# A change to a kernel

A Trainium2 kernel in raw Bass. Each change is traced through the code before it is run; then its result is given, and at the end why.

## The inputs

From the reference program:

~~~python
D_MODEL = 1024
BATCH = 1
SEQ = 512
DEPTH = 1
D_MIX = D_MODEL
HEAD_DIM = 64
RWKV_WIDTH = D_MIX // 2
SB_WIDTH = D_MIX - RWKV_WIDTH
RWKV_HEADS = RWKV_WIDTH // HEAD_DIM
SB_HEADS = SB_WIDTH // HEAD_DIM
DECAY_LORA = 64
ICLR_LORA = 64
SHIFT_COLS = 3 * RWKV_WIDTH + DECAY_LORA + ICLR_LORA
RWKV_COLS = SHIFT_COLS + RWKV_WIDTH
SB_COLS = 4 * SB_WIDTH
IN_COLS = RWKV_COLS + SB_COLS
Q_BLOCK = 128
NORM_EPS = 1e-6
GN_EPS = 64e-5
N_MIXERS = 4
CHUNK = 64
CONV_K = 5
PLE_DIM = 256
GDN_QK_HEADS = 8
GDN_V_HEADS = 16
GDN_HEAD_DIM = 128
GDN_KEY_WIDTH = GDN_QK_HEADS * GDN_HEAD_DIM
GDN_VAL_WIDTH = GDN_V_HEADS * GDN_HEAD_DIM
GDN_CONV_CH = 2 * GDN_KEY_WIDTH + GDN_VAL_WIDTH
GDN_IN = GDN_CONV_CH + GDN_VAL_WIDTH + 4 * GDN_V_HEADS
M2_D_INNER = 2 * D_MODEL
M2_HEAD_DIM = 64
M2_HEADS = M2_D_INNER // M2_HEAD_DIM
M2_GROUPS = 4
M2_HEADS_PER_GROUP = M2_HEADS // M2_GROUPS
M2_STATE = 128
M2_CONV_CH = M2_D_INNER + 2 * M2_GROUPS * M2_STATE
HG_EXPAND = 128
GLA_HEADS = 4
def setup_inputs(seed=0):
    out = dict(first_inputs(seed))
    for name, value in second_inputs(seed + 1).items():
        if name != "x":
            out[name + "_2"] = value
    return out
def setup_inputs(seed=0):
    import zlib
    import numpy as np
    out = dict(_drawn_inputs(seed))
    spreads = {}
    factors = {'decay_w2': 3.48,
     'k_k': 6.434,
     'k_a': 4.229,
     'rwkv_ln_w': 4.797,
     'rwkv_ln_b': 7.968,
     'sb_norm_g': 4.571,
     'gdn_norm_w_2': 5.218,
     'moe_b_group_2': 140.477,
     'moe_b_router_2': 18.805}
    for name, (base, spread) in spreads.items():
        noise = np.random.default_rng([zlib.crc32(name.encode()), seed]).standard_normal(out[name].shape)
        drawn = base * np.exp(spread * noise) if base else spread * noise
        out[name] = jnp.asarray(drawn.astype(out[name].dtype))
    for name, factor in factors.items():
        out[name] = (out[name] * factor).astype(out[name].dtype)
    return out
~~~

## The kernel

This version passes the check below. Parts that the changes do not touch are left out, as marked.

~~~python
from contextlib import ExitStack
import math
import numpy as np
import concourse.bass as bass
from concourse import mybir
F32 = mybir.dt.float32
U8 = mybir.dt.uint8
U32 = mybir.dt.uint32
I32 = mybir.dt.int32
ALU = mybir.AluOpType
ACT = mybir.ActivationFunctionType
X_AXIS = mybir.AxisListType.X
P = 128
SEQ, D = 512, 1024
NT = SEQ // P
ND = D // P
HD = 64
# ... lines 18 to 29 left out
LEVELS = 7
CLAMP = 80.0
LNCLAMP = 44.0
class Steps:
# ... lines 34 to 38 left out
    def step(self, name=None):
        self.k += 1
        if name is not None:
            self.names[name] = self.k
        n, self.owed = 1 + self.owed, 0
        return self.sem, self.unit * n
    def skip(self, name):
        self.k += 1
        self.names[name] = self.k
        self.owed += 1
# ... lines 49 to 55 left out
    def at(self, name, i=None):
        if "steps" in self.names or "per iteration" in self.names:
            return self.sem, self.value(self.names[name], i)
        return self.sem, self.value(self.names.get(name, 1), i)
# ... lines 60 to 77 left out
def build(nc, a, out, book):
# ... lines 79 to 89 left out
    ident = sb("ident", [P, P])
# ... lines 91 to 96 left out
    quad = sb("quad", [P, LEVELS - 1, 4, HD], U8)
# ... lines 98 to 106 left out
    ps = ctx.enter_context(nc.psum_tensor("ps", [P, 8, 512], F32))
# ... lines 108 to 175 left out
    def _(act):
        act.preload_act_table_set("natural_log_exp_and_others")
        for name, at, n in PARAMS:
# ... lines 179 to 185 left out
        act.wait_ge(*su_dve.at("c clamped"))
# ... lines 187 to 202 left out
    def _(pool):
# ... lines 204 to 211 left out
        keep(ident[:], GE[:], [[1, P]], ALU.is_ge, 0, -1)
        pool.nop().then_inc(*su_pool.step("ident"))
# ... lines 214 to 221 left out
        for e in range(2):
            er = slice(e * HD, e * HD + HD)
            link(pool.tensor_copy(identc[er, :], ident[er, er]))
        for lv in range(LEVELS - 1):
# ... lines 226 to 245 left out
    def _(pe):
        pe.wait_ge(*su_pool.at("ident"))
        pe.wait_ge(par_in, 16 * (len(PARAMS) + 4))
        pe.transpose(ps[:, 0, 0:61], prm[0:61, :], ident[0:61, 0:61])
        for h in range(2):
            pe.transpose(ps[:, 0, P + 80 * h:P + 80 * h + 80], cnv[0:80, h, :], ident[0:80, 0:80])\
# ... lines 252 to 261 left out
        for k in range(ND):
            for t in range(NT):
                mm = pe.transpose(ps[:, k, t * P:(t + 1) * P], xs[:, t, k * P:(k + 1) * P], ident[:])
# ... lines 265 to 267 left out
    def _(dve):
# ... lines 269 to 274 left out
        link(dve.tensor_scalar(ct[:, 0, :], par[:, PAR_C:PAR_C + 8], -CLAMP, None, ALU.max), "c clamped")
# ... lines 276 to 319 left out
    sig = take(2, SEQ)
# ... lines 321 to 340 left out
    Tc = take(2, NT, HD)
    TTc = take(2, NT, HD)
    Vc = take(2, NT, HD)
    HALF = (slice(0, HD), slice(HD, P))
# ... lines 345 to 367 left out
    rw_pe, rw_dve, rw_act, rw_pool = steps("rwkv_products"), steps("rwkv_vector"), steps("rwkv_scalar"), steps("rwkv_pool")
    lora_in, rw0_in, rw_in = sem("lora_in"), sem("rwkv_first_weights_in"), steps("rwkv_weights_in", 16)
    rw2_in = steps("rwkv_second_factors_in", 16)
    sb0_in, sb_in = sem("stick_first_weights_in"), steps("stick_weights_in", 16)
# ... lines 372 to 382 left out
    def _(sp):
# ... lines 384 to 392 left out
        sb_in.credit(sp)
        sp.wait_ge(*lo_pe.end())
        def body(n, last):
            for s in (rw_in, rw2_in, sb_in):
# ... lines 397 to 413 left out
            for j in range(4):
                sp.dma_start(wsb[:, :, j, :], w_in[:, :, bass.ds(n * -P + (sb_last - P + j * RW), P)]).then_inc(*sb_in.step("in"))
            sb_in.close()
        pairs_loop(sp, body)
    @runs("tensor")
    def _(pe):
        after(pe, SETUP)
        pe.wait_ge(lora_in, 16)
        for k in range(ND):
            mm = pe.matmul(ps[:, 0, :], wlora[:, k, :], hT[:, k, :], start=(k == 0), stop=(k == ND - 1))
        mm.then_inc(*lo_pe.step("z"))
        pe.wait_ge(rw0_in, 64)
        for j in range(4):
            for k in range(ND):
                mm = pe.matmul(ps[:, 1 + j, :], wq[:, k, j, :], hT[:, k, :], start=(k == 0), stop=(k == ND - 1))
            mm.then_inc(*lo_pe.step(f"proj {j}"))
        pe.wait_ge(sb0_in, 64)
        for j in range(2):
            for k in range(ND):
                mm = pe.matmul(ps[:, 5 + j, :], wsb[:, k, j, :], hT[:, k, :], start=(k == 0), stop=(k == ND - 1))
            mm.then_inc(*lo_pe.step(f"sb {j}"))
        lo_pe.close()
        NEXT = [(wsb, 0, "sb q"), (wsb, 1, "sb k"), (wq, 0, "proj 0"), (wq, 1, "proj 1"), (wq, 2, "proj 2"), (wq, 3, "projected")]
        KEPT = ["sb q", "sb k", "raw 0", "raw 1"]
        def next_products(n, lo, hi):
            for s in range(lo, hi):
                i, k = s // ND, s % ND
                w, j, name = NEXT[i]
                if k == 0 and i >= 2:
                    pe.wait_ge(*rw_act.at(KEPT[i - 2], n))
# ... lines 444 to 450 stand in the diff
            pe.wait_ge(*lo_act.end())
            pe.wait_ge(*lo_dve.end())
            pe.wait_ge(*lo_pool.end())
            pe.wait_ge(*rw_act.at("sb k", n - 1))
            for j in range(NT):
                for h in range(2):
                    r = slice(h * HD, h * HD + HD)
                    pe.matmul(ZP[h][:, OFF[j]:OFF[j] + WID[j]], qk[r, 1, j * P:(j + 1) * P], qk[r, 0, j * P:SEQ], start=(j < 3), stop=False)
            for h in range(2):
                for j in range(NT):
                    mm = pe.matmul(ZP[h][:, OFF[j]:OFF[j] + P], ident[:], NEG[:], start=False, stop=(j != 1))
                mm.then_inc(*rw_pe.step(f"sb z {h}"))
            pe.wait_ge(*rw_dve.at("var eps", n - 1))
            pe.wait_ge(*rw_act.at("raw 3", n - 1))
            pe.wait_ge(*rw2_in.at("in", n))
            for j in range(2):
# ... lines 467 to 473 stand in the diff
            pe.wait_ge(*rw_act.at("kk^2", n))
            pe.matmul(ps[:, 6, :], pairs[:], tmp2[:, 0, :], start=True, stop=True).then_inc(*rw_pe.step("kk sums"))
            def remainders(h):
                pe.wait_ge(*rw_dve.at(f"sb sp {h}", n))
                for j in range(NT):
                    o = OFF[j]
                    mm = pe.matmul(ZP[h][:, o:o + WID[j]], NGE2[:], spl[h][:, o:o + WID[j]], start=False, stop=(j == NT - 1),
                                   skip_group_check=True)
                    for i in range(j + 1, NT):
                        mm = pe.matmul(ZP[h][:, o + (i - j) * P:o + WID[j]], NON[:], spl[h][:, OFF[i]:OFF[i] + WID[i]],
                                       start=False, stop=(i == NT - 1), skip_group_check=True)
                mm.then_inc(*rw_pe.step(f"sb R {h}"))
            remainders(0)
            pe.wait_ge(*rw_act.at("sb g", n))
            for t in range(NT):
                for k in range(ND):
                    mm = pe.matmul(ps[:, 7, t * P:(t + 1) * P], hT[:, k, t * P:(t + 1) * P], wsb[:, k, 2, :],
                                   start=(k == 0), stop=(k == ND - 1))
            mm.then_inc(*rw_pe.step("sb v"))
            remainders(1)
            pe.wait_ge(*rw_dve.at("rkr", n))
            pe.matmul(ps[:, 6, :], pairs[:], tmp2[:, 1, :], start=True, stop=True).then_inc(*rw_pe.step("bonus sums"))
            pe.wait_ge(*rw_dve.at("factors", n))
            pe.wait_ge(*rw_pool.at("factors", n))
            pe.wait_ge(*rw_act.at("sb v", n))
            for c in range(NT):
                cs = slice(c * P, c * P + P)
                if c == 1:
                    pe.wait_ge(*rw_dve.at("bonus", n))
                if c >= 2:
                    pe.wait_ge(*rw_act.at(f"tok {c - 2}", n))
                for j, src in enumerate((BK[:, 0, cs], BK[:, 1, cs], rkv[:, 2, cs])):
                    mm = pe.transpose(ps[:, 7 - c % 2, j * P:(j + 1) * P], src, ident[:])
                mm.then_inc(*rw_pe.step(f"tok {c}"))
            pe.wait_ge(*rw_act.at("sb weights 1", n))
            for c in range(NT):
                cs = slice(c * P, c * P + P)
                if c >= 2:
                    pe.wait_ge(*rw_dve.at(f"Q 1 {c - 2}", n))
                for part in range(2):
                    for h in range(2):
                        r = slice(h * HD, h * HD + HD)
                        ar = AR[r, c, :, :].rearrange("p j t -> p (j t)")
                        mm = pe.matmul(ps[:, 2 * (c % 2) + h, 256 * part:256 * part + 256], BK[r, part, cs], ar, start=True, stop=True)
                        if part:
                            mm.then_inc(*rw_pe.step(f"Q {h} {c}"))
                for h in range(2):
                    r = slice(h * HD, h * HD + HD)
                    mm = pe.matmul(ps[:, 4 + h, cs], AR[r, c, 0, :], BK[r, 0, cs], start=True, stop=True)
                    if c == NT - 1:
                        mm.then_inc(*rw_pe.step(f"A {h}"))
# ... lines 525 to 535 stand in the diff
                        r = slice(h * HD, h * HD + HD)
# ... lines 537 to 542 stand in the diff
                    pe.wait_ge(*rw_dve.at(f"T {h} {lv - 1}", n))
                    pe.nop().then_inc(admitted, 1)
                    for c in range(NT):
                        if top:
                            mm = pe.matmul(ps[HALF[0], 1 + 3 * h, c * HD:(c + 1) * HD], N_[HALF[1], h, c, HALF[0]], TTc[HALF[1], h, c, :], start=True, stop=True)
                        else:
# ... lines 549 to 555 stand in the diff
                        mm.then_inc(*rw_pe.step("sb O"))
# ... lines 557 to 580 stand in the diff
                for h in range(2):
                    r = slice(h * HD, h * HD + HD)
                    pe.matmul(ps[:, 4 * h, 0:HD], AR[r, c, 0, :], S0[r, :], start=True, stop=False)
                    mm = pe.matmul(ps[:, 4 * h, 0:HD], Q[:, h, c, 2, :], tok[:, c, 2, r], start=False, stop=True)
# ... lines 585 to 591 stand in the diff
                    r = slice(h * HD, h * HD + HD)
                    mm = pe.matmul(ps[:, 1, r], TT_[:, h, c, :], RU[:, r], start=True, stop=True)
                mm.then_inc(*rw_pe.step(f"U {c}"))
                fill(c, 1)
                pe.wait_ge(*rw_act.at(f"U {c}", n))
                for h in range(2):
                    r = slice(h * HD, h * HD + HD)
                    pe.matmul(ps[r, 2, 0:HD], tok[:, c, 0, r], U[:, r], start=True, stop=False)
                    mm = pe.matmul(ps[r, 2, 0:HD], tok[:, c, 1, r], tok[:, c, 2, r], start=False, stop=True)
                mm.then_inc(*rw_pe.step(f"S1 {c}"))
                fill(c, 2)
                for h in range(2):
                    r = slice(h * HD, h * HD + HD)
                    pe.matmul(ps[r, 7, cs], U[:, r], Q[:, h, c, 1, :], start=True, stop=False)
                    pe.matmul(ps[r, 7, cs], tok[:, c, 2, r], Q[:, h, c, 3, :], start=False, stop=False)
                    mm = pe.matmul(ps[r, 7, cs], S0[r, :], AR[r, c, 1, :], start=False, stop=True)
                mm.then_inc(*rw_pe.step(f"Y {c}"))
                fill(c, 3)
            pe.wait_ge(*rw_act.at("Y", n))
            pe.matmul(ps[:, 7, :], pairs[:], ysb, start=True, stop=True).then_inc(*rw_pe.step("mean"))
            if not last:
                next_products(n, 40, 44)
            pe.wait_ge(*rw_act.at("Y dev^2", n))
            pe.matmul(ps[:, 7, :], pairs[:], ysq, start=True, stop=True).then_inc(*rw_pe.step("var"))
            if last:
                rw_pe.skip("projected")
                rw_pe.settle(pe)
            else:
                next_products(n, 44, 48)
# ... lines 621 to 623 left out
    def _(act):
# ... lines 625 to 628 left out
        S = lo_act
        act.wait_ge(*lo_pool.end())
        act.wait_ge(*lo_pe.at("z"))
        link(act.activation(loraraw[:, 1:SEQ + 1], ps[:, 0, :], ACT.Copy), "z")
        act.wait_ge(*lo_dve.at("clamped"))
# ... lines 634 to 636 left out
        for j in range(4):
            act.wait_ge(*lo_pe.at(f"proj {j}"))
            act.activation(mixraw[:, j, 1:SEQ + 1] if j < 3 else gpair, ps[:, 1 + j, :], ACT.Copy).then_inc(*lo_act.step())
        QSCALE = (HD ** -0.5, 1.0)
        for j in range(2):
            act.wait_ge(*lo_pe.at(f"sb {j}"))
            act.activation(qk[:, j, :], ps[:, 5 + j, :], ACT.Copy, scale=QSCALE[j]).then_inc(*lo_act.step())
        lo_act.close()
        S = rw_act
        rw_act.credit(act)
        def body(n, last):
            rw_act.begin(n)
            if last:
                first = 4
                act.wait_ge(*su_pool.at("zeros"))
                act.dma_start(yd[first * P:, :].rearrange("(p n) (c d) -> p (n c) d", p=P, d=256),
                              zeros[:].unsqueeze(1).to_broadcast([P, (NTAB - first) * (D // 256), 256])).then_inc(zeroed, 16)
            def logs(h):
                act.wait_ge(*rw_pe.at(f"sb z {h}", n))
                link(act.activation(wt[:, h, :], ZP[h], ACT.Abs))
                link(act.activation(wt[:, h, :], wt[:, h, :], ACT.Exp, scale=-1.0))
                link(act.activation(wt[:, h, :], wt[:, h, :], ACT.Ln, bias=1.0), f"sb ln {h}")
            def weights(h):
# ... lines 660 to 666 stand in the diff
            act.wait_ge(*rw_dve.at("k", n))
            act.activation(tmp2[:, 0, :], rkv[:, 1, :], ACT.Square, scale=pc[:, 5:6]).then_inc(*rw_act.step("kk^2"))
            logs(1)
            act.wait_ge(*rw_pe.at("sb g", n))
            act.activation(graw, ps[:, 7, :], ACT.Copy).then_inc(*rw_act.step("sb g"))
            act.wait_ge(*rw_dve.at("g clamped", n))
            link(act.activation(sg, sg, ACT.Exp, scale=-1.0))
            link(act.activation(sg, sg, ACT.Ln, bias=1.0))
            link(act.activation(sg, sg, ACT.Exp, scale=-1.0), "sigmoid g")
            act.wait_ge(*rw_dve.at("kk clamped", n))
            link(act.activation(kk, kk, ACT.Ln, scale=2.0 ** 24))
            act.activation(kk, kk, ACT.Exp, scale=-0.5, bias=lnshift[:, 0:1]).then_inc(*rw_act.step("kk rsqrt"))
            act.wait_ge(*rw_dve.at("centred", n))
            act.activation(fac[:, 0, :], mid, ACT.Exp, scale=-DECAY).then_inc(*rw_act.step())
            act.activation(E1, gsum, ACT.Exp, scale=-DECAY).then_inc(*rw_act.step())
            act.activation(E2, gsum, ACT.Exp, scale=DECAY).then_inc(*rw_act.step())
            act.activation(E3, E3, ACT.Exp, scale=-DECAY).then_inc(*rw_act.step("decays"))
            weights(0)
            act.wait_ge(*rw_pe.at("sb v", n))
            act.activation(vtok.rearrange("p t c -> p (t c)"), ps[:, 7, :], ACT.Copy).then_inc(*rw_act.step("sb v"))
            weights(1)
            for c in range(NT):
                act.wait_ge(*rw_pe.at(f"tok {c}", n))
                act.activation(tok[:, c, :, :].rearrange("p j t -> p (j t)"), ps[:, 7 - c % 2, 0:3 * P], ACT.Copy)\
                   .then_inc(*rw_act.step(f"tok {c}"))
            act.wait_ge(*rw_dve.at("sb g clamped", n))
            link(act.activation(sgs, sgs, ACT.Exp, scale=-1.0))
            link(act.activation(sgs, sgs, ACT.Ln, bias=1.0))
            link(act.activation(sgs, sgs, ACT.Exp, scale=-1.0), "sb sigmoid")
            for h in range(2):
                act.wait_ge(*rw_pe.at(f"A {h}", n))
                act.activation(N_[:, h, :, :].rearrange("p c t -> p (c t)"), ps[:, 4 + h, :], ACT.Copy)\
                   .then_inc(*rw_act.step(f"N {h}"))
            for lv in range(1, LEVELS):
                for h in range(2):
                    q = HALF[0] if lv == LEVELS - 1 else slice(0, P)
# ... lines 703 to 711 stand in the diff
                    act.activation(osq, ps[:, 7, :], ACT.Square).then_inc(*rw_act.step("sb O^2"))
            act.wait_ge(*rw_dve.at("sb sums eps", n))
            link(act.activation(osq, osq, ACT.Ln))
            act.activation(osq, osq, ACT.Exp, scale=-0.5).then_inc(*rw_act.step("sb rstd"))
            def keep(i, name):
                if last:
                    return rw_act.skip(name)
                act.wait_ge(*rw_pe.at(("sb q", "sb k", "proj 0", "proj 1", "proj 2", "projected")[i], n))
                src = ps[:, 5 + i % 2, :]
                if i < 2:
                    act.activation(qk[:, i, :], src, ACT.Copy, scale=QSCALE[i]).then_inc(*rw_act.step(name))
                elif i < 5:
                    act.activation(mixraw[:, i - 2, 1:SEQ + 1], src, ACT.Copy).then_inc(*rw_act.step(name))
                else:
                    act.activation(gpair, src, ACT.Copy).then_inc(*rw_act.step(name))
            act.wait_ge(*rw_dve.at("silu g", n))
            for c in range(NT):
                act.wait_ge(*rw_pe.at(f"RU {c}", n))
                act.activation(RU.rearrange("p (h t) -> p h t", h=2), ps[:, 0:5:4, 0:HD], ACT.Copy).then_inc(*rw_act.step(f"RU {c}"))
                act.wait_ge(*rw_pe.at(f"U {c}", n))
                if c:
                    act.wait_ge(*rw_pe.at(f"Y {c - 1}", n))
                act.activation(U, ps[:, 1, 0:P], ACT.Copy).then_inc(*rw_act.step(f"U {c}"))
                keep(c, ("sb q", "sb k", "raw 0", "raw 1")[c])
            act.wait_ge(*rw_pe.at(f"Y {NT - 1}", n))
            act.activation(ysb, ps[:, 7, :], ACT.Copy).then_inc(*rw_act.step("Y"))
# ... lines 738 to 750 left out
    def _(pool):
# ... lines 752 to 755 left out
        S = lo_pool
# ... lines 757 to 760 left out
        link(pool.memset(TT_[HALF[1], :, :, HALF[0]], 0.0))
# ... lines 762 to 766 left out
        def identity(S):
            pool.tensor_tensor(TTc.rearrange("p h c t -> p (h c) t"), repeat(identc[:], 2 * NT), repeat(ones[:, 0:HD], 2 * NT), ALU.mult)\
# ... lines 769 to 771 left out
        S = rw_pool
        rw_pool.credit(pool)
        def body(n, last):
# ... lines 775 to 781 left out
            for h in range(2):
                pool.wait_ge(*rw_dve.at(f"T {h} {LEVELS - 2}", n))
                for q in HALF:
                    link(pool.tensor_tensor(TT_[q, h, :, q], TTc[q, h, :, :], repeat(ones[q, 0:HD], NT), ALU.mult), f"TT {h}")
# ... lines 786 to 790 left out
    def _(dve):
        def link(ins, name=None):
            ins.then_inc(*S.step(name))
            dve.wait_ge(*S.last())
        def chunks(ap):
            return ap.rearrange("p (c t) -> p c t", c=NT)
        after(dve, SETUP)
        S = lo_dve
        dve.wait_ge(*lo_act.at("z"))
        mu = par[:, PAR_MULORA:PAR_MULORA + 1]
        link(dve.tensor_tensor(lora, loraraw[:, 0:SEQ], loraraw[:, 1:SEQ + 1], ALU.subtract))
        link(dve.scalar_tensor_tensor(out=lora, in0=lora, scalar=mu, in1=loraraw[:, 1:SEQ + 1], op0=ALU.mult, op1=ALU.add))
        link(dve.tensor_scalar(tmp2[0:HD, 0, :], lora[0:HD, :], -CLAMP / 2, None, ALU.max), "clamped")
        dve.wait_ge(*lo_act.at("exp"))
        link(dve.tensor_scalar(lora[0:HD, :], tmp2[0:HD, 0, :], 2.0, -1.0, ALU.mult, ALU.add))
        lo_dve.close()
        S = rw_dve
        rw_dve.credit(dve)
        def body(n, last):
            rw_dve.begin(n)
            dve.wait_ge(*lo_pool.end())
            dve.tensor_scalar(sbg, par[:, bass.ds(n * -1 + (PAR_SBG + NPAIR - 1), 1)], 1.0, None, ALU.mult).then_inc(*rw_dve.step())
            link(dve.tensor_scalar(pc[:, 0:10], par[:, bass.ds(n + PAR_PAIR, 10, 4)], 1.0, None, ALU.mult))
# ... lines 814 to 820 stand in the diff
                   .then_inc(*rw_dve.step(f"sb sp {h}"))
            for j in (1, 0, 2):
                if j == 1:
                    dve.wait_ge(*lo_act.end())
                dve.wait_ge(*rw_act.at(f"raw {j}", n - 1))
                link(dve.tensor_tensor(rkv[:, j, :], mixraw[:, j, 0:SEQ], mixraw[:, j, 1:SEQ + 1], ALU.subtract))
                link(dve.scalar_tensor_tensor(out=rkv[:, j, :], in0=rkv[:, j, :], scalar=pc[:, j:j + 1],
                                              in1=mixraw[:, j, 1:SEQ + 1], op0=ALU.mult, op1=ALU.add),
                     "k" if j == 1 else None)
                if j == 1:
                    softplus(0)
            dve.wait_ge(*rw_act.at("raw 3", n - 1))
            dve.tensor_scalar(sg, gpair, -LNCLAMP, None, ALU.max).then_inc(*rw_dve.step("g clamped"))
            dve.wait_ge(*rw_act.at("sigmoids", n))
            for c in range(NT):
                cs = slice(c * P, c * P + P)
                dve.tensor_tensor_scan(gsum[:, cs], ones[:], sig[:, 0, cs], 0.0, ALU.mult, ALU.add).then_inc(*rw_dve.step())
            dve.wait_ge(*rw_dve.last())
            link(dve.tensor_copy(mid, chunks(gsum)[:, :, HD - 1]))
            link(dve.tensor_tensor(chunks(gsum), chunks(gsum), bcast(mid, P), ALU.subtract))
            link(dve.tensor_tensor(E3, gsum, sig[:, 0, :], ALU.subtract), "centred")
            dve.wait_ge(*rw_pe.at("kk sums", n))
            link(dve.tensor_scalar(kk, ps[:, 6, :], 1e-24, None, ALU.max), "kk clamped")
            softplus(1)
            link(dve.tensor_scalar(tmp2[:, 0, :], sig[:, 1, :], -1.0, pc[:, 6:7], ALU.add, ALU.mult))
            dve.wait_ge(*rw_act.at("kk rsqrt", n))
            link(dve.scalar_tensor_tensor(out=kk, in0=rkv[:, 1, :], scalar=pc[:, 5:6], in1=kk, op0=ALU.mult, op1=ALU.mult))
            link(dve.scalar_tensor_tensor(out=rkv[:, 1, :], in0=tmp2[:, 0, :], scalar=1.0, in1=rkv[:, 1, :],
                                          op0=ALU.add, op1=ALU.mult), "k'")
            link(dve.scalar_tensor_tensor(out=tmp2[:, 1, :], in0=rkv[:, 0, :], scalar=pc[:, 7:8], in1=rkv[:, 1, :],
                                          op0=ALU.mult, op1=ALU.mult), "rkr")
            dve.wait_ge(*rw_act.at("decays", n))
            dve.scalar_tensor_tensor(out=AR[:, :, 0, :], in0=chunks(kk), scalar=-1.0, in1=chunks(E3),
                                     op0=ALU.mult, op1=ALU.mult).then_inc(*rw_dve.step())
            link(dve.tensor_tensor(BK[:, 0, :], kk, sig[:, 1, :], ALU.mult))
            dve.tensor_tensor(BK[:, 0, :], BK[:, 0, :], E2, ALU.mult).then_inc(*rw_dve.step("factors"))
            link(dve.tensor_tensor(fac[:, 1, 0:3], chunks(E1)[:, 0:3, P - 1], fac[:, 0, 1:4], ALU.mult))
            dve.wait_ge(*rw_pe.at("bonus sums", n))
            link(dve.tensor_tensor(bonus, ps[:, 6, :], rkv[:, 2, :], ALU.mult), "bonus")
            dve.wait_ge(*rw_act.at("sb g", n))
            dve.tensor_scalar(sgs, graw, -LNCLAMP, None, ALU.max).then_inc(*rw_dve.step("sb g clamped"))
            for c in range(NT):
                for h in range(2):
                    dve.wait_ge(*rw_pe.at(f"Q {h} {c}", n))
                    dve.tensor_tensor(Q[:, h, c, :, :].rearrange("p j t -> p (j t)"), ps[:, 2 * (c % 2) + h, :],
                                      maskQ.rearrange("p j t -> p (j t)"), ALU.mult).then_inc(*rw_dve.step(f"Q {h} {c}"))
            dve.wait_ge(*rw_pool.at("identity", n - 1))
            dve.wait_ge(*rw_dve.last())
            for h in range(2):
# ... lines 870 to 875 stand in the diff
                for h in range(2):
                    dve.wait_ge(*rw_pe.at(f"TT {h} {lv}", n))
                    hold(dve).then_inc(*rw_dve.step())
                    if lv < LEVELS - 1:
                        dve.copy_predicated(TTc[:, h, :, :], repeat(quad[:, lv, 0, :], NT), ps[:, 3 + 3 * h, 0:NT * HD].rearrange("p (c t) -> p c t", c=NT))\
                           .then_inc(*rw_dve.step(f"T {h} {lv}"))
# ... lines 882 to 887 stand in the diff
                if lv == 5:
                    dve.wait_ge(*rw_pe.at("sb O sums", n))
                    dve.wait_ge(*rw_act.at("sb O^2", n))
                    dve.tensor_scalar(osq, ps[:, 0, :], 1.0 / HD, NORM_EPS, ALU.mult, ALU.add).then_inc(*rw_dve.step("sb sums eps"))
            link(dve.memset(S0, 0.0), "S0 0")
            for c in range(NT - 1):
                dve.wait_ge(*rw_pe.at(f"S1 {c}", n))
                link(dve.tensor_tensor(S1, ps[:, 2, 0:HD], S0, ALU.add))
                dve.wait_ge(*rw_pe.at(f"Y {c}", n))
                link(dve.tensor_scalar(S0, S1, fac[:, 1, c:c + 1], None, ALU.mult), f"S0 {c + 1}")
                if c == 0:
                    dve.wait_ge(*rw_act.at("sb rstd", n))
                    link(dve.scalar_tensor_tensor(out=osb, in0=osb, scalar=sbg, in1=osq, op0=ALU.mult, op1=ALU.mult))
                    dve.tensor_tensor(yT[:, bass.ds(n * -1 + (2 * NPAIR - 1), 1), :].rearrange("p a (i b) -> p (a i) b", b=NT),
                                      osb.rearrange("p (b i) -> p i b", b=NT), sgs.rearrange("p (i b) -> p i b", b=NT), ALU.mult)\
                       .then_inc(*rw_dve.step())
            dve.wait_ge(*rw_pe.at("mean", n))
            link(dve.scalar_tensor_tensor(out=ysb, in0=ps[:, 7, :], scalar=-1.0 / HD, in1=ysb, op0=ALU.mult, op1=ALU.add),
                 "Y dev")
            dve.wait_ge(*rw_pe.at("var", n))
            link(dve.tensor_scalar(ysq, ps[:, 7, :], 1.0 / HD, GN_EPS, ALU.mult, ALU.add), "var eps")
            dve.wait_ge(*rw_act.at("rstd", n))
            link(dve.tensor_tensor(ysb, ysb, ysq, ALU.mult))
# ... lines 911 to 930 left out
    def _(pe):
# ... lines 932 to 941 left out
        for k in range(ND):
            for t in range(NT):
                mm = pe.transpose(ps[:, k, t * P:(t + 1) * P], xtok[:, t, k * P:(k + 1) * P], ident[:])
# ... lines 945 to 947 left out
    def _(act):
# ... lines 949 to 957 left out
        for k in range(ND):
            act.wait_ge(*o1_pe.at(f"x^T {k}"))
            act.activation(hT[:, k, :], ps[:, k, :], ACT.Copy).then_inc(*o1_act.step(f"hT {k}"))
# ... lines 961 to 1032 left out
    last = Stage(steps("last_head_products"), steps("last_head_vector"), steps("last_head_scalar"),
                 ago=Stage(loop.pe, loop.dve, loop.act, LOOPS - 1))
# ... lines 1035 to 1092 left out
    def _(pe):
# ... lines 1094 to 1156 left out
        def solved(s, st):
            cc = blocks(st)
            if st == 0:
                pe.wait_ge(*s.ago.dve.at(f"T 1 {LEVELS - 1}", s.ago.i))
# ... lines 1161 to 1198 left out
        def v_tokens(s, scan):
# ... lines 1200 to 1205 left out
            for c in range(NT):
                cs = slice(c * P, c * P + P)
                for e in range(2):
                    mm = pe.transpose(ps[:, 7 - c // 2, 256 * (c % 2) + P * e:256 * (c % 2) + P * e + P], cv[:, 2 + e, cs], ident[:])
            mm.then_inc(*s.pe.step("v tokens"))
        def k_tokens(s):
            pe.wait_ge(*s.act.at("v tokens", s.i))
            for c in range(NT):
                cs = slice(c * P, c * P + P)
                mm = pe.transpose(ps[:, 6, cs], cv[:, 1, cs], ident[:])
            mm.then_inc(*s.pe.step("k tokens"))
        def y_columns(s, tokens):
# ... lines 1218 to 1220 left out
            for e in range(2):
                for c in range(NT):
                    mm = pe.transpose(ps[:, 7 - e, c * P:(c + 1) * P], oacc[:, c, e, :], ident[:])
                mm.then_inc(*s.pe.step(f"o^T {e}"))
        def levels(s, scan):
            for g in range(2):
# ... lines 1227 to 1230 left out
                for m in range(8):
                    for q in HALF:
                        mm = pe.matmul(small(3 * g + 2, m)[q, :], Nn[q, 2 * g + m // 4, m % 4, q], ident[q, q], start=True, stop=True)
                mm.then_inc(*s.pe.step(f"N^T {g}"))
            for lv in range(1, LEVELS):
                top = lv == LEVELS - 1
                for st in range(3):
                    if st < 2:
# ... lines 1239 to 1244 left out
                        if top:
                            for m in (0, 2, 1, 3, 4, 6, 5, 7):
                                to, of = HALF if m % 4 < 2 else HALF[::-1]
                                mm = pe.matmul(small(3 * g, m)[to, :], Nn[of, 2 * g + m // 4, m % 4, to], TTgc[of, g, m, :], start=True, stop=True)
                        else:
                            for m in range(8):
                                for q in HALF:
                                    mm = pe.matmul(small(3 * g, m)[q, :], Nn[q, 2 * g + m // 4, m % 4, q], TTgc[q, g, m, :], start=True, stop=True)
                        mm.then_inc(*s.pe.step(f"V {g} {lv}"))
                        if top:
                            for m in (0, 2, 1, 3, 4, 6, 5, 7):
                                q = HALF[m % 4 // 2]
                                mm = pe.matmul(small(3 * g + 1, m)[q, :], TTgc[q, g, m, :], ident[q, q], start=True, stop=True)
                            mm.then_inc(*s.pe.step(f"Tt {g} {lv}"))
                    if st:
                        g = st - 1
                        pe.wait_ge(*s.act.at(f"T {g} {lv}" if top else f"V {g} {lv}", s.i))
                        if not top:
                            pe.wait_ge(*s.dve.at(f"turned {g} {lv}", s.i))
                        pe.nop().then_inc(admitted, 1)
                        for m in (0, 2, 1, 3, 4, 6, 5, 7):
                            for q in (HALF[m % 4 // 2],) if top else HALF:
# ... lines 1267 to 1272 left out
                if lv == LEVELS - 2 and scan:
# ... lines 1274 to 1346 left out
    def _(act):
        def link(ins, S, name=None):
# ... lines 1349 to 1351 left out
        S = ab_act
        act.wait_ge(*ab_pe.at("ab"))
        link(act.activation(ab.rearrange("p t c -> p (t c)"), ps[:, 0, 0:256], ACT.Copy), S, "ab")
# ... lines 1355 to 1365 left out
        for d in range(2):
            r = slice(32 * d, 32 * d + 32)
            link(act.activation(gcT[r, :], ps[r, 2 + d, :], ACT.Copy), S, "rows")
        ab_act.close()
        def centre(s, j):
            act.wait_ge(*s.pe.at("projected" if PLACE[j] == 3 else f"proj {j}", s.i))
            act.wait_ge(*s.dve.at("columns", s.i))
            act.activation(cv[:, j, :], ps[:, 6 + PLACE[j] % 2, :], ACT.Copy, scale=taps[:, TAPS // 2, j:j + 1])\
               .then_inc(*s.act.step(f"centre {j}"))
        def sigmoid(s, j):
            act.wait_ge(*s.dve.at(f"clamped {j}", s.i))
# ... lines 1377 to 1395 left out
        def keep_v(s, st):
# ... lines 1397 to 1399 left out
            act.activation(fl(vn), ps[:, 0, :], ACT.Copy).then_inc(*s.act.step(f"v' {st}"))
        def scaled_q(s, st):
# ... lines 1402 to 1404 left out
            for b in range(4):
                act.activation(qs[:, b, :], ps[:, 2, b * P:(b + 1) * P], ACT.Copy, scale=pcg[:, 3, cc[b // 2], b:b + 1])\
                   .then_inc(*s.act.step(f"qS {st}"))
        def identity(s):
            act.wait_ge(*s.dve.at("silu 3", s.i))
            act.wait_ge(*s.dve.at("unit 0", s.i))
            act.activation(TTgc.rearrange("p g m t -> p (g m) t"), repeat(identc[:], 16), ACT.Copy).then_inc(*s.act.step("identity"))
        def keep_z(s, half):
# ... lines 1413 to 1415 left out
            act.activation(zr[:, 2 * half:2 * half + 2, :].rearrange("p t c -> p (t c)"), ps[:, 7 - half, :], ACT.Copy)\
               .then_inc(*s.act.step(f"z raw {half}"))
        def sigmoid_z(s, k):
            act.wait_ge(*(s.act.at(("z exp", "z ln")[k - 1], s.i) if k else s.dve.at("z clamped", s.i)))
# ... lines 1420 to 1430 left out
        def keep_y(s, e):
            act.wait_ge(*s.pe.at(f"o^T {e}", s.i))
            at = slice(2 * LOOPS + e, 2 * LOOPS + e + 1) if s.i is None else bass.ds(s.i * 2 + e, 1)
            act.activation(yT[:, at, :].rearrange("p a t -> p (a t)"), ps[:, 7 - e, :], ACT.Copy).then_inc(*s.act.step(f"y {e}"))
        def levels(s, scan):
# ... lines 1436 to 1438 left out
            act.activation(qkc, cv[:, 0:2, :], ACT.Copy).then_inc(*s.act.step("q k"))
            for lv in range(1, LEVELS):
                if lv == LEVELS - 1 and scan:
                    for e in (1, 0):
                        keep_y(s, e)
                for g in range(2):
                    act.wait_ge(*s.pe.at(f"V {g} {lv}", s.i))
                    act.activation(Vgc[:, g, :, :].rearrange("p m t -> p (m t)"), ps[:, 3 * g, :], ACT.Copy).then_inc(*s.act.step(f"V {g} {lv}"))
                    if lv == LEVELS - 1:
                        act.wait_ge(*s.pe.at(f"Tt {g} {lv}", s.i))
                        act.activation(Tgc[:, g, :, :].rearrange("p m t -> p (m t)"), ps[:, 3 * g + 1, :], ACT.Copy).then_inc(*s.act.step(f"T {g} {lv}"))
# ... lines 1450 to 1454 left out
                if lv == 1:
                    act.wait_ge(*s.pe.at("v tokens", s.i))
                    act.activation(vtk.rearrange("p c e t -> p (c e t)").rearrange("p (b t) -> p b t", b=2)[:, 0, :], ps[:, 7, :], ACT.Copy)\
                       .then_inc(*s.act.step())
                    act.activation(vtk.rearrange("p c e t -> p (c e t)").rearrange("p (b t) -> p b t", b=2)[:, 1, :], ps[:, 6, :], ACT.Copy)\
                       .then_inc(*s.act.step("v tokens"))
                if lv == 2:
# ... lines 1462 to 1464 left out
                    act.activation(ktok.rearrange("p c t -> p (c t)"), ps[:, 6, :], ACT.Copy).then_inc(*s.act.step("k tokens"))
# ... lines 1466 to 1538 left out
    def _(pool):
        after(pool, OUT1)
        pool.wait_ge(*ab_pe.at("ab"))
        for c in range(NT):
            for rows_, b0, cols in ((HALF[1], 0, HALF[0]), (HALF[0], 2, HALF[1])):
# ... lines 1544 to 1547 left out
    def _(dve):
        def link(ins, S, name=None):
# ... lines 1550 to 1552 left out
        S = ab_dve
# ... lines 1554 to 1593 left out
        def convolve(s, j):
# ... lines 1595 to 1602 left out
            dve.tensor_scalar(ctmp[:, j, :], cv[:, j, :], -LNCLAMP, None, ALU.max).then_inc(*s.dve.step(f"clamped {j}"))
# ... lines 1604 to 1645 left out
        def output(s, st):
# ... lines 1647 to 1650 left out
            for d in range(2):
# ... lines 1652 to 1654 left out
                elif st < NT // 2:
# ... lines 1656 to 1660 left out
        def z_clamped(s):
            for half in range(2):
                dve.wait_ge(*s.act.at(f"z raw {half}", s.i))
            dve.tensor_scalar(zg, zr, -LNCLAMP, None, ALU.max).then_inc(*s.dve.step("z clamped"))
# ... lines 1665 to 1691 left out
        def put_blocks(s, g, lv):
# ... lines 1693 to 1695 left out
            if lv < LEVELS - 2:
                dve.wait_ge(*s.dve.at(f"T {g} {lv}", s.i))
                dve.transpose(Tgc[:, g, :, :].rearrange("p m t -> p (m t)"), TTgc[:, g, :, :].rearrange("p m t -> p (m t)"))\
                   .then_inc(*s.dve.step(f"turned {g} {lv + 1}"))
        def levels(s, scan):
# ... lines 1701 to 1708 left out
            for lv in range(1, LEVELS):
                for g in range(2):
                    dve.wait_ge(*s.pe.at(f"T {g} {lv}", s.i))
                    if lv < LEVELS - 1:
                        put_blocks(s, g, lv)
                        continue
                    for d in range(2):
                        q, b0 = HALF[d], slice(2 * d, 2 * d + 2)
                        for c in range(2):
                            dve.tensor_tensor(TTg[q, 2 * g + c, b0, HALF[1 - d]], tiles4(ps[:, 3 * g + 2, :])[q, c, b0, :],
# ... lines 1719 to 1729 left out
                if lv == LEVELS - 2:
                    for g in range(2):
                        dve.wait_ge(*s.dve.at(f"T {g} {lv}", s.i))
                        for q in HALF:
# ... lines 1734 to 1830 left out
    both = take(NT, NEXP)
# ... lines 1832 to 1911 left out
    def _(pe):
# ... lines 1913 to 1927 left out
        for t in range(NT + 1):
            if t < NT:
                pe.wait_ge(*o2_dve.at(f"x2 {t}"))
                for k in range(ND):
                    mm = pe.transpose(ps[:, 2 * t + k // 4, P * (k % 4):P * (k % 4) + P], xtok[:, t, k * P:(k + 1) * P], ident[:])
# ... lines 1933 to 1939 left out
        for k in range(2):
            for t in range(NT):
                mm = pe.transpose(ps[:, 1 + k, t * P:(t + 1) * P], ptok[:, t, k * P:(k + 1) * P], ident[:])
# ... lines 1943 to 1957 left out
    def _(act):
        after(act, GDN)
        for t in range(NT + 1):
            if t < NT:
                rsqrt_of(act, o2_dve, o2_act, t, "x2")
            if t:
                u = t - 1
                act.wait_ge(*o2_pe.at(f"x^T {u}"))
                act.activation(hT[:, :, u * P:(u + 1) * P], ps[:, 2 * u:2 * u + 2, :].rearrange("p b (k c) -> p (b k) c", k=4), ACT.Copy)\
                   .then_inc(*o2_act.step(f"hT {u}"))
        act.wait_ge(*o2_pe.at("p^T"))
        act.activation(pT, ps[:, 1:3, :], ACT.Copy).then_inc(*o2_act.step())
# ... lines 1970 to 2155 left out
        S = ex["pool"]
# ... lines 2157 to 2167 left out
    def _(pe):
        def turn(b):
            for k in range(ND):
                mm = pe.transpose(ps[:, k // 4, P * (k % 4):P * (k % 4) + P], xg[:, b, :].rearrange("p (c k) -> p k c", k=ND)[:, k, :], ident[:])
            return mm
        n_it = iterations(pe)
        S = ex["pe"]
# ... lines 2175 to 2179 left out
        with pe.Fori(0, n_it) as i:
            S.begin(i)
            for b in range(2):
# ... lines 2183 to 2195 left out
                for f in range(2):
                    mm = pe.transpose(ps[:, 4, f * P:(f + 1) * P], gh[:, b, 0:HID].rearrange("p (c f) -> p f c", f=2)[:, f, :], ident[:])
# ... lines 2198 to 2209 left out
    def _(act):
        def turned(b, S, name):
            for c in range(2):
                act.activation(xgT[:, b, 4 * c:4 * c + 4, :].rearrange("p k t -> p (k t)"), ps[:, c, :], ACT.Copy).then_inc(*S.step(name))
# ... lines 2214 to 2220 left out
        turned(0, ex0["act"], "xg^T 0")
        ex0["act"].close()
        S = ex["act"]
# ... lines 2224 to 2227 left out
        with act.Fori(0, n_it) as i:
            S.begin(i)
            for b in range(2):
                o = 1 - b
                act.wait_ge(*ex["dve"].at(f"clamped {b}", i))
                sigmoid(b, S, f"sigmoid {b}")
                act.wait_ge(*ex["pe"].at(f"xg^T {o}", i))
                turned(o, S, f"xg^T {o}")
                act.wait_ge(*ex["pe"].at(f"h^T {b}", i))
                act.activation(hgT[:, b, :, :].rearrange("p f t -> p (f t)"), ps[:, 4, 0:2 * P], ACT.Copy).then_inc(*S.step(f"h^T {b}"))
# ... lines 2238 to 2243 left out
    def _(dve):
# ... lines 2245 to 2250 left out
        S = ex["dve"]
        S.credit(dve)
        with dve.Fori(0, n_it) as i:
            S.begin(i)
            for b in range(2):
                dve.wait_ge(*ex["pe"].at(f"gate {b}", i))
                dve.wait_ge(*S.last())
                dve.tensor_scalar(gh[:, b, 0:HID], ps[:, 2, 0:HID], -LNCLAMP, None, ALU.max).then_inc(*S.step(f"clamped {b}"))
# ... lines 2259 to 2306 left out
    def _(pe):
# ... lines 2308 to 2315 left out
        def turn_x(t):
            pe.wait_ge(*fin_dve.at(f"x3 {t}"))
            pe.wait_ge(*fin_act.at(f"xT {t - 1}" if t else f"proj {NT - 1}"))
            for k in range(ND):
                mm = pe.transpose(ps[:, 6 + k // 4, P * (k % 4):P * (k % 4) + P], xtok[:, t, k * P:(k + 1) * P], ident[:])
# ... lines 2321 to 2323 left out
        for t in range(NT):
            b0 = 2 * (t % 3)
            pe.wait_ge(*fin_act.at(f"xT {t}"))
            if t >= 3:
                pe.wait_ge(*fin_dve.at(f"clamped {t - 3}"))
            for h in range(2):
# ... lines 2330 to 2334 left out
                elif t < NT - 1:
# ... lines 2336 to 2338 left out
    def _(act):
# ... lines 2340 to 2343 left out
        for t in range(NT):
            act.wait_ge(*fin_pe.at(f"proj {t}"))
            act.activation(pproj[:, t, :].rearrange("p (h c) -> p h c", h=2), ps[:, 2 * t:2 * t + 2, :], ACT.Copy)\
               .then_inc(*fin_act.step(f"proj {t}"))
        def keep_x(t):
            act.wait_ge(*fin_pe.at(f"x^T {t}"))
            act.activation(xT[:, t, :, :].rearrange("p k c -> p (k c)").rearrange("p (h c) -> p h c", h=2), ps[:, 6:8, :], ACT.Copy)\
               .then_inc(*fin_act.step(f"xT {t}"))
        def sigmoid_x(t):
            act.wait_ge(*fin_dve.at(f"clamped {t}"))
# ... lines 2354 to 2369 left out
    def _(dve):
# ... lines 2371 to 2373 left out
        def clamp_gate(t):
# ... lines 2375 to 2377 left out
            link(dve.tensor_scalar(s.rearrange("p (h c) -> p h c", h=2), ps[:, b0:b0 + 2, :], -LNCLAMP, None, ALU.max), f"clamped {t}")
# ... lines 2379 to 2441 left out
~~~

## The check

Each version is built for the chip and then run in the instruction-level simulator with its race detector on. The run must end, and the outputs must be finite and agree with the reference within bounds. A version can fail by a data race, a semaphore race, a deadlock, NaN or inf, wrong values, a read of memory that it has not written, or a refusal by the build. The simulator fills memory that was never written with NaN and refuses most reads of bytes that still belong to an earlier tile. The race detector takes semaphore waits and drains, with what follows from them, as order. Queue order serves between TensorE's matmuls and transposes, except in the row-tile case below; on another engine it does not order a compute instruction's write after an earlier compute instruction's read, whatever the distance. It also counts as data races, when nothing orders them, two engines on one PSUM bank and 32-partition quadrant, reads included; two matmuls from different row tiles of one tiling mode into one bank and quadrant; and two Pool instructions in which different Q7 cores both read or both write the same 16 partitions, the cores being counted from each operand's start partition. A wait on an engine's compute instruction covers its earlier compute instructions. Most reads of SBUF or PSUM bytes last written under another tensor's name are refused, padding included.

## Change 1, to the kernel above

~~~diff
--- before.py
+++ after.py
@@ -444,7 +444,7 @@
                 mm = pe.matmul(ps[:, 5 + i % 2, :], w[:, k, j, :], hT[:, k, :], start=(k == 0), stop=(k == ND - 1))
                 if k == ND - 1:
                     mm.then_inc(*rw_pe.step(name))
-        SLOT = [0, 3, 5, 8, 10]
+        SLOT = [0, 2, 4, 6, 8]
         rw_pe.credit(pe)
         def body(n, last):
             rw_pe.begin(n)
@@ -467,7 +467,7 @@
                 r = slice(j * HD, j * HD + HD)
                 mm = pe.matmul(ps[:, 7 - j, :], w2a2[r, :], lora[r, :], start=True, stop=True)
                 mm.then_inc(*rw_pe.step("decay a"))
-            pe.wait_ge(*rw_dve.at("sig clamped", n))
+            pe.wait_ge(*rw_dve.at("sig clamped 0", n))
             for k in range(ND):
                 mm = pe.matmul(ps[:, 7, :], wsb[:, k, 3, :], hT[:, k, :], start=(k == 0), stop=(k == ND - 1))
             mm.then_inc(*rw_pe.step("sb g"))
@@ -525,11 +525,16 @@
             pe.wait_ge(*rw_dve.at(f"Q 1 {NT - 1}", n))
             for h in range(2):
                 pe.wait_ge(*rw_act.at(f"N {h}", n))
-            def flipped(h, name, halves=HALF):
+            def flipped(h, name):
+                q = HALF[0]
                 for c in range(NT):
-                    for q in halves:
-                        mm = pe.matmul(ps[q, 2 + 3 * h, c * HD:(c + 1) * HD], TTc[q, h, c, :], ident[q, q], start=True, stop=True)
+                    mm = pe.matmul(ps[q, (2, 7)[h], c * HD:(c + 1) * HD], TTc[q, h, c, :], ident[q, q], start=True, stop=True)
                 mm.then_inc(*rw_pe.step(name))
+            def among_levels(lo, hi):
+                if not last:
+                    next_products(n, lo, hi)
+                elif hi == ND:
+                    rw_pe.skip(NEXT[0][2])
             def attended(js):
                 for j in js:
                     for h in range(2):
@@ -537,6 +542,9 @@
                         mm = pe.matmul(ps[r, 7, j * P:SEQ], vtok[:, j, r], wt[:, h, OFF[j]:OFF[j] + WID[j]], start=(j == 0),
                                        stop=(j == NT - 1))
                 return mm
+            if not last:
+                pe.wait_ge(*sb_in.at("in", n))
+            among_levels(0, 2)
             for lv in range(1, LEVELS):
                 top = lv == LEVELS - 1
                 for h in range(2):
@@ -549,7 +557,8 @@
                             for q in HALF:
                                 mm = pe.matmul(ps[q, 1 + 3 * h, c * HD:(c + 1) * HD], N_[q, h, c, q], TTc[q, h, c, :], start=True, stop=True)
                     mm.then_inc(*rw_pe.step(f"V {h} {lv}"))
-                    flipped(h, f"T {h} {lv}", HALF[0:1] if top else HALF)
+                    if top:
+                        flipped(h, f"T {h} {lv}")
                 if lv < 3:
                     mm = attended((0, 1) if lv == 1 else (2, 3))
                     if lv == 2:
@@ -557,24 +566,31 @@
                 if lv == 5:
                     pe.wait_ge(*rw_act.at("sb O^2", n))
                     pe.matmul(ps[:, 0, :], pairs[:], osq, start=True, stop=True).then_inc(*rw_pe.step("sb O sums"))
+                if top:
+                    among_levels(6, 7)
                 for h in range(2):
-                    pe.wait_ge(*rw_act.at(f"T {h} {lv}", n))
+                    pe.wait_ge(*rw_act.at(f"T {h} {lv}" if top else f"V {h} {lv}", n))
+                    if not top:
+                        pe.wait_ge(*rw_dve.at(f"turned {h} {lv}", n))
                     pe.nop().then_inc(admitted, 1)
                     for c in range(NT):
                         for q in HALF[0:1] if top else HALF:
                             mm = pe.matmul(ps[q, 3 + 3 * h, c * HD:(c + 1) * HD], Tc[q, h, c, :], Vc[q, h, c, :], start=True, stop=True)
                     mm.then_inc(*rw_pe.step(f"TT {h} {lv}"))
+                if lv in (3, 4, 5):
+                    among_levels(lv - 1 if lv < 5 else 4, lv if lv < 5 else 6)
+            among_levels(7, ND)
             for h in range(2):
                 pe.wait_ge(*rw_dve.at(f"T {h} {LEVELS - 1}", n))
                 pe.wait_ge(*rw_pool.at(f"TT {h}", n))
             pe.wait_ge(*rw_dve.at("sb sums eps", n))
             def fill(c, slot):
                 if last:
-                    for s in range(10 * c + SLOT[slot], 10 * c + SLOT[slot + 1]):
+                    for s in range(ND + 8 * c + SLOT[slot], ND + 8 * c + SLOT[slot + 1]):
                         if s % ND == ND - 1:
                             rw_pe.skip(NEXT[s // ND][2])
                 else:
-                    next_products(n, 10 * c + SLOT[slot], 10 * c + SLOT[slot + 1])
+                    next_products(n, ND + 8 * c + SLOT[slot], ND + 8 * c + SLOT[slot + 1])
             for c in range(NT):
                 cs = slice(c * P, c * P + P)
                 pe.wait_ge(*rw_dve.at(f"S0 {c}", n))
@@ -585,7 +601,6 @@
                 mm.then_inc(*rw_pe.step(f"RU {c}"))
                 if c == 0 and not last:
                     pe.wait_ge(*rw_in.at("in", n))
-                    pe.wait_ge(*sb_in.at("in", n))
                 fill(c, 0)
                 pe.wait_ge(*rw_act.at(f"RU {c}", n))
                 for h in range(2):
@@ -660,7 +675,7 @@
                 act.wait_ge(*rw_pe.at(f"sb R {h}", n))
                 act.activation(wt[:, h, :], ZP[h], ACT.Exp).then_inc(*rw_act.step(f"sb weights {h}"))
             logs(0)
-            act.wait_ge(*rw_dve.at("sig clamped", n))
+            act.wait_ge(*rw_dve.at("sig clamped 1", n))
             link(act.activation(sig, sig, ACT.Exp, scale=-1.0))
             link(act.activation(sig, sig, ACT.Ln, bias=1.0))
             link(act.activation(sig, sig, ACT.Exp, scale=-1.0), "sigmoids")
@@ -703,9 +718,10 @@
                     act.wait_ge(*rw_pe.at(f"V {h} {lv}", n))
                     act.activation(Vc[q, h, :, :].rearrange("p c t -> p (c t)"), ps[q, 1 + 3 * h, 0:NT * HD], ACT.Copy)\
                        .then_inc(*rw_act.step(f"V {h} {lv}"))
-                    act.wait_ge(*rw_pe.at(f"T {h} {lv}", n))
-                    act.activation(Tc[q, h, :, :].rearrange("p c t -> p (c t)"), ps[q, 2 + 3 * h, 0:NT * HD], ACT.Copy)\
-                       .then_inc(*rw_act.step(f"T {h} {lv}"))
+                    if lv == LEVELS - 1:
+                        act.wait_ge(*rw_pe.at(f"T {h} {lv}", n))
+                        act.activation(Tc[q, h, :, :].rearrange("p c t -> p (c t)"), ps[q, (2, 7)[h], 0:NT * HD], ACT.Copy)\
+                           .then_inc(*rw_act.step(f"T {h} {lv}"))
                 if lv == 3:
                     act.wait_ge(*rw_pe.at("sb O", n))
                     act.activation(osb, ps[:, 7, :], ACT.Copy).then_inc(*rw_act.step("sb O"))
@@ -814,7 +830,7 @@
             dve.wait_ge(*rw_pe.at("decay a", n))
             for j in range(2):
                 dve.tensor_scalar(sig[:, j, :], ps[:, 7 - j, :], pc[:, 3 + j:4 + j], -LNCLAMP, ALU.add, ALU.max)\
-                   .then_inc(*rw_dve.step("sig clamped"))
+                   .then_inc(*rw_dve.step(f"sig clamped {j}"))
             def softplus(h):
                 dve.wait_ge(*rw_act.at(f"sb ln {h}", n))
                 dve.scalar_tensor_tensor(out=spl[h], in0=ZP[h], scalar=0.0, in1=wt[:, h, :], op0=ALU.max, op1=ALU.add)\
@@ -870,6 +886,12 @@
                 hold(dve).then_inc(*rw_dve.step())
                 for q in HALF:
                     dve.copy_predicated(TTc[q, h, :, :], repeat(quad[q, 0, 0, :], NT), Q[q, h, :, 0, q]).then_inc(*rw_dve.step(f"T {h} 0"))
+            def turned(lv):
+                for h in range(2):
+                    dve.wait_ge(*rw_dve.at(f"T {h} {lv - 1}", n))
+                    dve.transpose(Tc[:, h, :, :].rearrange("p c t -> p (c t)"), TTc[:, h, :, :].rearrange("p c t -> p (c t)"))\
+                       .then_inc(*rw_dve.step(f"turned {h} {lv}"))
+            turned(1)
             dve.wait_ge(*rw_act.at("sigmoid g", n))
             link(dve.tensor_tensor(sg, sg, gpair, ALU.mult), "silu g")
             for lv in range(1, LEVELS):
@@ -882,6 +904,8 @@
                     else:
                         dve.tensor_copy(TT_[HALF[0], h, :, HALF[1]], ps[HALF[0], 3 + 3 * h, 0:NT * HD].rearrange("p (c t) -> p c t", c=NT))\
                            .then_inc(*rw_dve.step(f"T {h} {lv}"))
+                if lv < LEVELS - 2:
+                    turned(lv + 1)
                 if lv == 2:
                     dve.wait_ge(*rw_act.at("sb sigmoid", n))
                     dve.tensor_tensor(sgs, sgs, graw, ALU.mult).then_inc(*rw_dve.step())
~~~

### Trace

1. Diff in order.
 - `SLOT` becomes 0,2,4,6,8.
 - The PE wait becomes "sig clamped 0", which guards bank 7.
 - `flipped` writes only HALF[0], into bank 2 or 7.
 - `among_levels` is new and issues `next_products` steps 0..7 (bank 5, `wsb`) inside the levels.
 - The `sb_in` wait moves ahead of the levels.
 - The flip runs only at the top level.
 - The TT wait becomes act "V h lv" plus dve "turned h lv".
 - `fill` starts at ND + 8c.
 - Act waits "sig clamped 1" and copies `Tc` only at the top.
 - DVE names its two sig steps separately and adds `turned`, a DVE transpose of `TTc` into `Tc`.

2. Sig names. DVE reads `ps[:, 7 - j, :]`, so j=0 is bank 7 and j=1 is bank 6. PE then writes only bank 7 ("sb g") and waits for step 0. The next bank 6 writer, "kk sums", waits `rw_act.at("kk^2")`. Act issues that after its wait on "sig clamped 1". Act's Exp over both halves of `sig` waits for step 1, which covers step 0. Both reads are closed.

3. Is a DVE transpose the right function? The Trainium skill's page on the Vector engine says it transposes 32×32 blocks independently and cannot do a full larger one. Level 0 fills 2-wide blocks and level lv fills 2^(lv+1). `turned(lv)` reads T lv-1, whose blocks are 2^lv wide: lv=1 gives 2, lv=3 gives 8, lv=5 gives 32. All lie inside diagonal 32-blocks, and the off-diagonal 32-blocks of the identity-seeded `TTc` are zero, so transposing each in place equals the full 64×64 transpose. At lv=6 the blocks are 64 wide, and there the PE flip remains. Calls: `turned(1)` before the loop, then `lv < 5` gives turned 2..5. PE asks for "turned h lv" at lv 1..5 only. The counts match. Operands are F32 [128, 256] in SBUF on both sides, with SBUF output as that page gives for this path.

4. `turned` hazards on `TTc`.
 - RAW: it waits `rw_dve.at(f"T {h} {lv - 1}")` on its own semaphore. At lv=1 the name "T h 0" covers the two `q` steps, and the later one is what is kept.
 - WAR: copy_predicated "T h lv" overwrites `TTc` after the transpose read it, and DVE queue order does not count. It waits for PE "TT h lv", before which PE waited for dve "turned h lv". This orders lv 1..5.

5. `Tc` hazards. Turned(lv+1) overwrites what PE read in TT h lv. DVE has waited for that through `rw_pe.at(f"TT {h} {lv}")`. At the top, act writes `Tc[HALF[0]]` after PE "T h 6". That was issued after PE's wait on dve "T h 5", which covers turned 5, and after the PE TT h 5 reads. In the next iteration turned(1) follows DVE's wait on "TT h 6", which followed PE's wait for act "T h 6". TT at the top reads only HALF[0], as written. Could `Tc` share bytes with a buffer still read at turned(1)? The allocations around `take` are left out; nothing printed shows such sharing.

6. Removed waits. PE formerly waited act "T h lv", which also covered `Vc`. It now waits act "V h lv" directly. V h lv+1 rewriting bank 1 or 4 still follows act's read. Act's `Vc` rewrite at lv+1 waits PE "V h lv+1", issued after TT h lv. Row tiles: V at the top uses rows 64.. into partitions 0..63, where lv=5 used rows 0..63. PE's wait on act "V h 5" separates the two.

7. Bank 5. Step 0 of `next_products` has i=0, bank 5. The previous writer there is A 1 (`ps[:, 4 + h, cs]`), read by act "N 1". PE waits for N 0 and N 1 before the levels. Levels use banks 1,4 for V, 3,6 for TT, 7 for attended, 0 for sums, and 2,7 for the top flip. None is 5, so the open accumulation keeps its bits through start at s=0 and stop at s=7. Ranges: 0-2, lv3 2-3, lv4 3-4, lv5 4-6, top 6-7, then 7-8. The eight steps are contiguous, with `hi == ND` only once.

8. Top flip banks. Bank 2 last held Q products, and PE waited for "Q 1 3". Bank 7 held sb O; at lv 5 PE waits "sb O^2", whose act instruction follows the sb O copy of the same bank. Act reads `(2, 7)[h]`, the same pair. S1 in bank 2 and Y in bank 7 come after TT at the top, before which PE waited both act "T h 6". Row tile 0 in bank 7 follows K=128 matmuls, separated by that act wait.

9. Fills. c=0 gives s 8..15 (i=1, bank 6). DVE's last bank 6 read is "T 1 6", waited before the scan. c=1 gives 16..23 (i=2, bank 5) and waits act "sb q", which act does after U 0; PE issued U 0 already. c=3 gives 32..39 (i=4), waiting "raw 0" kept after U 2, with proj 0 finished at c=1. The remaining 40..47 are unchanged. Each keep(c) waits a product finished earlier: "sb q" in the levels, "sb k" at c=0, proj 0 at c=1, proj 1 at c=2. No cycle appears. With `last`, skips fall at s=7, 15, 23, 31, 39, matching the steps in count and position.

10. Weights. Can the earlier `sb_in` wait hang? The last old `wsb` readers in the body are "sb g" and "sb v", both issued before the levels. The SP waits before its DMAs are left out. If they depended on something later than the levels, PE would block; printed lines show no such need. `wq` is first read at i=2, after the `rw_in` wait kept at c=0.

11. DVE and act order. Turned(1) precedes the wait on "sigmoid g", which act made long before. At lv 2 DVE waits "sb sigmoid" after turned(3), and act issues that before the N copies. Act waits V0, T0, V1, T1 at the top in PE's issue order.

12. Weighing. The riskiest new access is the DVE transpose into `Tc`, closed by the 32-wide limit at lv 5 and by the PE wait on "turned h lv". The bank 5 product is closed by the N waits. The unseen SP lines and `take` aliasing are the residue. The forecast is a pass.

Verdict before the run: it passes the check (chance of passing: 83 in 100).

### Result

The version passed the check. It also gave the right result on a Trainium2 chip.

## Why change 1 passed

A near version failed with a data race:

~~~text
PsumBankConflict: PSUM bank conflict (core 0): Activation READ(ps) and the earlier PE WRITE(ps) both use PSUM bank 2, partitions 0-31, and nothing orders them: the earlier instruction is PE instruction #424 and engine Activation is only synchronized with PE instructions through #416.
Prior Instruction I-1092 :  PE Matmult out=[dt.float32@ps_set+1472:[[4096, 64], [1, 64]]] in=[dt.float32@ident_set:[[128, 64], [1, 64]], dt.float32@arena_set+17760:[[20480, 64], [1, 64]]] start_tensor_calc=True stop_tensor_calc=True tile_size=(64, 64) tile_position=(0, 0)  update:S[rwkv_products]++1
[cut]
~~~

From that version to this one:

~~~diff
--- before.py
+++ after.py
@@ -529,5 +529,5 @@
                 q = HALF[0]
                 for c in range(NT):
-                    mm = pe.matmul(ps[q, 2, (NT * h + c) * HD:(NT * h + c + 1) * HD], TTc[q, h, c, :], ident[q, q], start=True, stop=True)
+                    mm = pe.matmul(ps[q, (2, 7)[h], c * HD:(c + 1) * HD], TTc[q, h, c, :], ident[q, q], start=True, stop=True)
                 mm.then_inc(*rw_pe.step(name))
             def among_levels(lo, hi):
@@ -721,5 +721,5 @@
                     if lv == LEVELS - 1:
                         act.wait_ge(*rw_pe.at(f"T {h} {lv}", n))
-                        act.activation(Tc[q, h, :, :].rearrange("p c t -> p (c t)"), ps[q, 2, NT * HD * h:NT * HD * (h + 1)], ACT.Copy)\
+                        act.activation(Tc[q, h, :, :].rearrange("p c t -> p (c t)"), ps[q, (2, 7)[h], 0:NT * HD], ACT.Copy)\
                            .then_inc(*rw_act.step(f"T {h} {lv}"))
                 if lv == 3:
~~~

The place where it could most easily have broken is the remaining top-level flip. For each h, the PE issues "T h 6" and Activation then copies it out. The PE does not wait for that copy before issuing the h=1 products.

In the near version both halves went to bank 2, at columns `(NT * h + c) * HD`. Offset 1472 in 4096-element rows is bank 2, column 448, so h=1, c=3: the last "T 1 6" matmul. The Activation read is likely the "T 0 6" copy, which waits only for "T 0 6". That fits "synchronized with PE instructions through #416" against #424, eight instructions later: likely four V and four flip matmuls. The columns are disjoint, but the bank and partitions are shared.

The rule comes from the check and the message, and the PSUM page agrees: guard by bank and quadrant, not by address.

Here `(2, 7)[h]` gives each half its own bank, in both the write and the copy. Before the change, `2 + 3 * h` did the same with banks 2 and 5; bank 5 now holds the product begun by `among_levels`. Bank 7 is free because the PE waits for "sb O^2" at lv 5. The later "S1" and "Y" writes follow the waits for "T h 6".

The trace in hindsight. The forecast was right. Step 8 decided it: it cleared what banks 2 and 7 held before and showed that Activation reads the same pair. It did not ask whether the h=1 flip can run beside the h=0 copy, the very pair that failed in the near version; separate banks answer it. Step 3's 32-wide argument is sound, since `turned` stops at lv 5. Steps 5 and 10 rested on left-out lines, the `take` allocations and the SP waits; the pass shows no fault from either in the simulator, and the chip run gave the right result.

To carry over. When a change moves PSUM outputs to free a bank, check whether one half's copy-out can overlap the other half's matmul in the same bank and quadrant; disjoint columns do not separate them.
